# A change to a kernel

A Trainium2 kernel in raw Bass. Each change is traced through the code before it is run; then its result is given, and at the end why.

## The inputs

From the reference program:

~~~python
D_MODEL = 2048
BATCH = 1
SEQ = 256
DEPTH = 1
DEC_BATCH = 8
DEC_SEQ = 1
PAST_LEN = 2048
PAGE_SIZE = 128
MIX_WIDTH = D_MODEL
GLA_WIDTH = MIX_WIDTH // 2
RWKV_WIDTH = MIX_WIDTH - GLA_WIDTH
GLA_HEADS = 4
GLA_DV = GLA_WIDTH // GLA_HEADS
GLA_DK = GLA_DV // 2
GLA_KEY_WIDTH = GLA_HEADS * GLA_DK
GLA_GATE_RANK = 16
GLA_GATE_NORMALIZER = 16.0
GLA_CHUNK = 64
RWKV_HEAD = 64
RWKV_HEADS = RWKV_WIDTH // RWKV_HEAD
RWKV_W_RANK = 64
RWKV_A_RANK = 64
RWKV_G_RANK = 128
GLA_SPLITS = (GLA_KEY_WIDTH, GLA_KEY_WIDTH, GLA_WIDTH, GLA_GATE_RANK, GLA_WIDTH)
RWKV_SPLITS = (RWKV_WIDTH, RWKV_W_RANK, RWKV_WIDTH, RWKV_WIDTH, RWKV_A_RANK, RWKV_G_RANK)
GLA_COLS = sum(GLA_SPLITS)
RWKV_COLS = sum(RWKV_SPLITS)
IN_COLS = GLA_COLS + RWKV_COLS
N_GROUPS = 4
EXPERTS_PER_GROUP = 8
TOP_K_IN_GROUP = 2
EXPERT_FF = 512
NORM_EPS = 1e-6
GLA_NORM_EPS = 1e-5
RWKV_GN_EPS = 64e-5
kernel_name = 'hymba_gla_rwkv7_hmoe_adaln'
~~~

The reference program's inputs, by name, type and shape:

~~~text
x_prompt: float32 [1, 256, 2048]
x_sample: float32 [8, 1, 2048]
state_gla: float32 [1, 8, 4, 128, 256]
state_rwkv: float32 [1, 8, 16, 64, 64]
state_shift: float32 [1, 8, 3328]
c_prompt: float32 [1, 2048]
c_sample: float32 [8, 2048]
w_ada: float32 [1, 2048, 12288]
b_ada: float32 [1, 12288]
norm_mix: float32 [1, 2048]
norm_ffn: float32 [1, 2048]
w_in: float32 [1, 2048, 6416]
gla_gate_w2: float32 [1, 16, 512]
gla_gate_b: float32 [1, 512]
gla_norm: float32 [1, 256]
rwkv_mu: float32 [1, 3328]
rwkv_w0: float32 [1, 1024]
rwkv_w2: float32 [1, 64, 1024]
rwkv_a0: float32 [1, 1024]
rwkv_a2: float32 [1, 64, 1024]
rwkv_g2: float32 [1, 128, 1024]
rwkv_k_k: float32 [1, 1024]
rwkv_k_a: float32 [1, 1024]
rwkv_r_k: float32 [1, 16, 64]
rwkv_gn_w: float32 [1, 1024]
rwkv_gn_b: float32 [1, 1024]
w_out: float32 [1, 2048, 2048]
w_router_group: float32 [1, 2048, 4]
w_router_expert: float32 [1, 2048, 32]
w_exp_gate: float32 [1, 4, 8, 2048, 512]
w_exp_up: float32 [1, 4, 8, 2048, 512]
w_exp_down: float32 [1, 4, 8, 512, 2048]
norm_final: float32 [2048]
w_ada_final: float32 [2048, 4096]
b_ada_final: float32 [4096]
~~~

## The kernel

This version passes the check below. Parts that the changes do not touch are left out, as marked.

~~~python
from contextlib import ExitStack
import numpy as np
import concourse.bass as bass
from concourse import mybir
F32 = mybir.dt.float32
F32R = mybir.dt.float32r
I32 = mybir.dt.int32
ALU = mybir.AluOpType
ACT = mybir.ActivationFunctionType
AX = mybir.AxisListType
P = 128
D = 2048
KD = D // P
NP_ = 256
NS = 8
NT = NP_ + NS
TC = NP_ // P
COND = 1 + NS
CPAD = 32
# ... lines 20 to 35 left out
STEPS = 6
# ... lines 37 to 45 left out
def hymba_layer(nc, x_prompt, x_sample, state_gla, state_rwkv, state_shift, c_prompt, c_sample,
# ... lines 47 to 52 left out
    with ctx:
        sems = {}
        def S(name):
            if name not in sems:
                sems[name] = ctx.enter_context(nc.semaphore(name))
            return sems[name]
# ... lines 59 to 252 left out
        IN_DEST = [*range(24), TWA, TG7, *range(TK7, TK7 + 8), *range(TR, TR + 8), *range(TV7, TV7 + 8)]
# ... lines 254 to 285 left out
        def wide_slot(step):
            return ring[:, step % 3 * 2 * RING:(step % 3 + 1) * 2 * RING]
# ... lines 288 to 317 left out
        def _(sp):
            def ada_load(sec):
                src = ada_src(sec)
                for i in range(8):
                    rnd, s = 2 * sec + i // 4, i % 4
                    if rnd > 0:
                        sp.wait_ge(S("ring_free"), MIX_SLOTS * (rnd - 1) + s + 1)
                    sp.dma_start(slot(s).rearrange("p (k c) -> p k c", c=D), src[:, 2 * i:2 * i + 2, :])\
                        .then_inc(S(f"ring_full{s}"), 16)
            sp.dma_start(c_row[0:1, :], c_prompt).then_inc(S("c_in"), 16)
            sp.dma_start(c_row[1:COND, :], c_sample).then_inc(S("c_in"), 16)
            ada_load(M_SH1)
            ada_load(M_SC1)
            def in_load(u, parts):
                if u < 3:
                    sp.wait_ge(S("ring_free"), 13 + u)
                else:
                    sp.wait_ge(S("in_ps"), 2 * (u - 3) + 2)
                w = slot(u % 3).rearrange("p (k c) -> p k c", c=256)
                for at, col, width in parts:
                    sp.dma_start(w[:, :, at:at + width], w_in[0, :, col:col + width].rearrange("(k p) c -> p k c", p=P))\
                        .then_inc(S(f"ring_full{u % 3}"), 16)
            def in_unit(u):
                if u < 12:
                    in_load(u, [(0, u * 256 + (GATE_RANK if u >= 8 else 0), 256)])
                elif u == 12:
                    in_load(12, [(0, GCOLS + 1024, RD), (RD, GCOLS + 3136, RD), (P, GCOLS + 3200, P)])
                else:
                    first, col = ((13, 1088), (17, 0), (21, 2112))[(u - 13) // 4]
                    in_load(u, [(0, GCOLS + col + (u - first) * 256, 256)])
            def early_load(j):
                if j >= 3:
                    sp.wait_ge(S("r2_free"), j - 2)
                sec, k = 2 + j // KD, j % KD
                sp.dma_start(early_slot(j), w_ada[0, k * P:(k + 1) * P, sec * D:(sec + 1) * D])\
                    .then_inc(S(f"r2_full{j % 3}"), 16)
            for u in range(3):
                in_unit(u)
            for j in range(3):
                early_load(j)
            for t in range(1, 45):
                if t % 2:
                    in_unit((t + 5) // 2)
                if t < len(EARLY_PER_TILE):
                    for j in range(early_from(t), early_from(t + 1)):
                        if j + 3 < EARLY:
                            early_load(j + 3)
            def ada_load2(weights, sec, at, peeled=0, pieces=range(PIECES)):
                for i in pieces:
                    s = R2_SLOTS[i % 3]
                    if i < peeled:
                        sp.wait_ge(S("in_ps"), (IN_TILES - 4, IN_TILES - 2, IN_TILES)[i])
                    else:
                        before = i - 3 if i >= 3 else (-2, -1, -3)[i]
                        sp.wait_ge(S("r2_free"), EARLY + (sec - 4) * PIECES + before + 1)
                    src = weights[:, bass.ds(at * D, D)].rearrange("(k p) c -> p k c", p=P)
                    sp.dma_start(slot(s).rearrange("p (k c) -> p k c", c=D), src[:, 2 * i:2 * i + 2, :])\
                        .then_inc(S(f"r2_full{s}"), 16)
            ada_load2(w_ada[0], 4, 4, peeled=3, pieces=range(5))
            sp.wait_ge(S("so_evac"), 7)
            for tile, part, col, width in SHIFT_PARTS:
                at = tile * P + part
                sp.dma_start(ss_prompt[0, :, col:col + width], shift_out[0:1, at:at + width]).then_inc(S("ss_out"), 16)
                sp.dma_start(ss_sample[0, :, col:col + width], shift_out[1:COND, at:at + width])\
                    .then_inc(S("ss_out"), 16)
            ada_load2(w_ada[0], 4, 4, pieces=range(5, PIECES))
            ada_load2(w_ada[0], 5, 5)
            ada_load2(w_ada_final, 6, 0)
            ada_load2(w_ada_final, 7, 1)
            def out_load(i):
                s = out_slot(i)
                if i >= 4:
                    sp.wait_ge(S("out_ps"), 2 * (i - 4) + 2)
                elif s == 3:
                    sp.wait_ge(S("rs_out"), 16 * RD // SI)
                    sp.wait_ge(S("ys_row"), RD // SI)
                    sp.wait_ge(*once("sr_ps"))
                else:
                    sp.wait_ge(S("r2_free"), EARLY + 3 * PIECES + (6, 7, 8)[i])
                sp.dma_start(slot(s).rearrange("p (k c) -> p k c", c=256),
                             w_out[0, :, i * 256:(i + 1) * 256].rearrange("(k p) c -> p k c", p=P))\
                    .then_inc(S(f"ring_full{s}"), 16)
            for i in range(8):
# ... lines 401 to 408 stand in the diff
                else:
                    sp.wait_ge(S("out_ps"), KD)
# ... lines 411 to 422 stand in the diff
            sp.wait_ge(*once("cap_ready"))
            count = sp.value_load(most[0:1, 0:1], min_val=0, max_val=NP_)
            with sp.If(count > CAP):
                with sp.Fori(1, PASSES) as ps:
                    with sp.Fori(0, NPAIRS) as i:
                        for step in range(STEPS):
                            expert_load(i, step, ps * (NPAIRS * STEPS) + i * STEPS + (step - 2))
            for b in (0, 1, 2, 3, 4, 5, 6, 7):
                if b in END_DVE:
                    sp.wait_ge(S("yo_d"), END_DVE.index(b) + 1)
                else:
                    sp.wait_ge(S("yo_p"), END_ACT.index(b) + 1)
                cols = slice((b // 2) * BANK, (b // 2 + 1) * BANK)
                sp.dma_start(y_prompt[0, (b % 2) * P:(b % 2 + 1) * P, cols], y_tok[:, b % 2, cols]).then_inc(S("y_out"), 16)
            sp.wait_ge(S("yo_d"), len(END_DVE))
            sp.wait_ge(S("yo_p"), len(END_ACT))
            sp.dma_start(y_sample[:, 0, :].rearrange("b (k d) -> (b k) d", d=P), ys_all).then_inc(S("y_out"), 16)
            sp.wait_ge(S("y_out"), 144)
        @block.gpsimd
        def _(pool):
            link = Chain(pool, "consts")
            link(pool.memset(ident[:], 0.0))
            link(pool.memset(bones[:], 0.0))
            link(pool.memset(ones[:], 1.0))
            link(pool.memset(head_at[:], 0.0))
            link(pool.memset(gla_at[:], 0.0))
            pool.iota(idx_f, pattern=[[1, P]], base=0, channel_multiplier=0).then_inc(S("iotas"), 1)
            pool.iota(idx_p, pattern=[[0, P]], base=0, channel_multiplier=1).then_inc(S("iotas"), 1)
            link(pool.affine_select(out=ident[:], in_=ident[:], compare_op=ALU.not_equal, fill=1.0, base=0,
                                    pattern=[[-1, P]], channel_multiplier=1))
            link(pool.affine_select(out=mstrict[:], in_=ones[:], compare_op=ALU.is_gt, fill=0.0, base=0,
                                    pattern=[[1, P]], channel_multiplier=-1))
            for h in range(2):
                r = slice(RD * h, RD * h + RD)
                link(pool.memset(bones[r, r], 1.0))
                link(pool.memset(head_at[r, 14 + h:15 + h], 1.0))
            link(pool.memset(gla_at[:, GLA_H - 1:GLA_H], 1.0))
            assert link.n == N_CONSTS
            for tile, part, col, width in SHIFT_PARTS:
                at = tile * P + part
                pool.dma_start(shift_row[:, at:at + width], state_shift[0, :, col:col + width])\
                    .then_inc(S("shift_in"), 16)
            pool.dma_start(gl_w, w_in[0, :, D:D + GATE_RANK].rearrange("(k p) c -> p k c", p=P)).then_inc(S("shift_in"), 16)
            def gs_load(j):
                h, a = j // 2, j % 2
                pool.dma_start(gs[j % 4], state_gla[0, 4 * a:4 * a + 4, h].rearrange("b k v -> k b v"))\
                    .then_inc(S(f"gs_in{j % 4}"), 16)
            pool.wait_ge(*once("gst_ps"))
            for j in range(4):
                gs_load(j)
            pool.wait_ge(*once("gst_evac"))
            pool.dma_start(sg_prompt[0, 0].rearrange("h k v -> k h v"), sg_new).then_inc(S("state_out"), 16)
            for j in range(8):
                h, a = j // 2, j % 2
                pool.wait_ge(S("gs_s"), j + 1)
                pool.dma_start(sg_sample[0, 4 * a:4 * a + 4, h].rearrange("b k v -> k b v"), gs[j % 4])\
                    .then_inc(S(f"gs_out{j % 4}"), 16)
                if j >= 1 and j + 3 < 8:
                    pool.wait_ge(S("gs_om"), j)
                    pool.wait_ge(S(f"gs_out{(j - 1) % 4}"), 16)
                    gs_load(j + 3)
            def masks_apart():
                mlink = Chain(pool, "consts", N_CONSTS)
                mlink(pool.tensor_copy(lm[CH:P, :, 0:CH], lm[CH:P, :, CH:P]))
                for h in range(2):
                    r = slice(CH * h, CH * h + CH)
                    for a, op in enumerate((ALU.is_gt, ALU.is_ge)):
                        mlink(pool.affine_select(out=lm[r, a, CH:P], in_=ones[r, 0:CH], compare_op=op, fill=0.0, base=0,
                                                 pattern=[[1, CH]], channel_multiplier=-1))
                mlink(pool.memset(mturn, 0.0))
                odd = ceye.rearrange("p (m a) -> p m a", a=2)[:, :, 1:2]
                mlink(pool.tensor_copy(mturn.rearrange("p (m a) -> p m a", a=2)[:, :, 0:1], odd))
                mlink(pool.tensor_copy(spread_to.rearrange("p (h d) -> p h d", d=RD),
                                       ident[0:RH, 0:RH].unsqueeze(2).to_broadcast([RH, RH, RD])))
                assert mlink.n == N_CONSTS + N_MASKS
            pool.wait_ge(S("gs_kv"), 8)
            pool.dma_start(wa2[0:RD, :], rwkv_w2[0]).then_inc(S("low_rank_in"), 16)
            pool.dma_start(wa2[RD:P, :], rwkv_a2[0]).then_inc(S("low_rank_in"), 16)
            pool.wait_ge(S("lv_sel"), LEVELS + 1)
            masks_apart()
# ... lines 503 to 511 left out
            for first, last in ((0, 7), (7, 14), (14, 16)):
                at = (pj_flat[:, TWA * NT:TWA * NT + 252], pj_flat[:, TGL * NT:TGL * NT + 252], rstd[:, 0:72])[first // 7]
                at = at.rearrange("p (k c) -> p k c", c=NG + NEXP)
                rows = slice(first * P, last * P)
# ... lines 516 to 533 left out
            STEPS = 20
# ... lines 535 to 613 left out
            for i, b in enumerate(END_ACT):
                pool.wait_ge(S("yo_a"), i + 1)
                dst, row, _ = y_end(b)
                pool.tensor_tensor(dst, dst, row, ALU.add).then_inc(S("yo_p"), 1)
        @block.scalar
        def _(act):
# ... lines 620 to 630 left out
            for g, group in enumerate(rows):
                at = 0
                for v in group:
# ... lines 634 to 638 left out
                    else:
                        n = v.shape[0] // P
# ... lines 641 to 679 left out
            def evac(t):
                act.wait_ge(S("in_ps"), t + 1)
                src, d = pb[t % 2][:, 0:NT], IN_DEST[t]
                if t >= GLA_TILES:
                    act.activation(pj[:, d, :], src, ACT.Identity, scale=om_mu[:, d - TR:d - TR + 1])
                    act.copy(so_raw[:, d - TR, :], src[:, NP_ - 1:NT]).then_inc(S("ev_a"), 1)
                elif t % 2 == 0:
                    act.activation(pj[:, d, :], src, ACT.Identity, scale=GLA_DK ** -0.5 if t < TK else 1.0)\
# ... lines 688 to 807 left out
            def rate_out(first, n):
                for i in range(first, first + n):
                    t = i % 8
                    act.wait_ge(S("rs_ps"), i + 1)
                    dst, at = ((t0, V_W0), (rb, V_A0))[i // 8]
                    act.activation(dst[:, t, :], pb[2 + i % 4][:, 0:NT], ACT.Sigmoid, bias=vecs[:, at + t:at + t + 1])\
                        .then_inc(S("rs_evac"), 1)
            def decay(x, src, scale):
                return act.activation(x[:, :, 0:NP_], src[:, :, 0:NP_], ACT.Exp, scale=scale)
# ... lines 817 to 873 left out
            for v, src in ((0, rr), (2, rk), (3, rv), (4, ra), (5, rb)):
                last = act.copy(sv[:, :, v, :], src[:, :, NP_:NT])
# ... lines 876 to 892 left out
            def eight(bank):
                return pb[bank][:].rearrange("p (j n) -> p j n", n=CH)
            P_BANKS = (0, 2)
            for c in range(NCH):
# ... lines 897 to 901 left out
                def turned_out(i, dst, bank):
                    act.wait_ge(S("ck_v"), c * 3 + (i + 1))
                    act.copy(dst, eight(bank)).then_inc(S("ck_ve"), 1)
# ... lines 905 to 1006 left out
            def moe_gather_out(ga, b, bank):
                act.wait_ge(S("m_ga"), ga + (b + 1))
                for j in range(4):
                    k = 4 * b + j
                    last = act.activation(own(xg[:, k:k + 1, :]),
                                          own(pb[bank][:, j * P:(j + 1) * P].rearrange("p (k s) -> p k s", s=P)),
                                          ACT.Identity, bias=shx[:, k, 0:1])
                last.then_inc(S("m_xga"), 1)
            def moe_pair(t, ga):
                def gate_out(e):
                    act.wait_ge(S("m_step"), t * STEPS + STEP_GATE[e] + 1)
                    act.activation(sg2[:, e], pb[0][:, e * 256:(e + 1) * 256], ACT.Silu).then_inc(S("m_sg"), 1)
                def hidden_out(e):
# ... lines 1020 to 1022 left out
                    act.copy(hid_t[SLOT:P, e], turned[:, 1]).then_inc(S("m_ht"), 1)
                def down_out(e):
                    for n in range(2):
                        if n == 0:
                            act.wait_ge(S("m_yb"), t * 2 + e + 1)
                        else:
                            act.wait_ge(S("m_step"), t * STEPS + STEP_DOWN[e] + 1)
# ... lines 1030 to 1074 left out
            for b in END_ACT:
                act.wait_ge(S("yo_ps"), b + 1)
                dst, _, c = y_end(b)
                rows = dst.shape[0]
                act.activation(dst, pb[END_BANKS[b % 6]][0:rows, :], ACT.Identity, scale=ms_tok[0:rows, c:c + 1])\
                    .then_inc(S("yo_a"), 1)
        @block.vector
        def _(dve):
# ... lines 1083 to 1120 left out
            def ada(sec):
                n = sec
                dve.wait_ge(S("ada_tr"), n + 1)
                src = pb[6][:].rearrange("p (j g r) -> p g j r", j=4, g=4)[:, :, :, 0:COND]
                dst = mod[:, bass.ds(sec, 1)].rearrange("p o (g j) r -> p (o g) j r", g=4)
                b = vecs[:, bass.ds(sec * KD + V_ADA, KD)].rearrange("p (g j) -> p g j", g=4)
                dve.tensor_tensor(dst, src, b.unsqueeze(3).to_broadcast([P, 4, 4, COND]), ALU.add)\
# ... lines 1128 to 1154 left out
            def evac(t):
                src, d = pb[t % 2], IN_DEST[t]
                if t >= GLA_TILES:
# ... lines 1158 to 1162 left out
                    dve.scalar_tensor_tensor(out=pj[:, d, 1:NP_], in0=src[:, 0:NP_ - 1], scalar=mu, in1=pj[:, d, 1:NP_],
                                             op0=ALU.mult, op1=ALU.add).then_inc(S("ev_d"), 1)
                elif t % 2:
                    dve.wait_ge(S("in_ps"), t + 1)
                    dve.tensor_scalar(pj[:, d, :], src[:, 0:NT], GLA_DK ** -0.5 if t < TK else 1.0, None, ALU.mult)\
# ... lines 1168 to 1223 left out
            def level_select(l):
                dve.wait_ge(S("lv_ps"), l + 1)
                src = [pb[2 + 2 * (l % 2) + i][:].rearrange("p (h n) -> p h n", n=P) for i in range(2)]
                if l == 0:
                    dve.tensor_copy(at0[:, :, P:NP_], src[0]).then_inc(S("lv_sel"), 1)
# ... lines 1229 to 1231 left out
                dve.copy_predicated(at0[:, :, 0:P], m, src[0])
                dve.copy_predicated(at1, m, src[1]).then_inc(S("lv_sel"), 1)
# ... lines 1234 to 1290 left out
            for a in range(2):
                first = CPAD - NS + 4 * a
                last = dve.tensor_reduce(one_row[:, a:a + 1], ident[:, first:first + 3 * (CPAD + 1) + 1:CPAD + 1], axis=AX.X, op=ALU.add)
# ... lines 1294 to 1398 left out
            def over(m, *lead):
                for _ in lead:
                    m = m.unsqueeze(1)
                return m.to_broadcast([P, *lead, m.shape[-1]])
# ... lines 1403 to 1406 left out
            def sums(bank, g):
                n = g.stop - g.start
                return pb[bank][:, 0:8 * n].rearrange("p (t n) -> p t n", n=n)
# ... lines 1410 to 1413 left out
            def gn_centre(n, bank):
                g = GROUPS[n]
                dve.wait_ge(S("gn_ps"), gn_step(n, 0))
                dve.scalar_tensor_tensor(out=y8[:, :, g], in0=sums(bank, g), scalar=-1.0 / RD, in1=y8[:, :, g],
                                         op0=ALU.mult, op1=ALU.add).then_inc(S("gn_dve"), 1)
            def gn_variance(n, bank):
                g = GROUPS[n]
                dve.wait_ge(S("gn_ps"), gn_step(n, 1))
                dve.tensor_scalar(rb[:, :, g], sums(bank, g), 1.0 / RD, GN_EPS, ALU.mult, ALU.add).then_inc(S("gn_dve"), 1)
            def gn_finish(n, bank):
# ... lines 1424 to 1435 left out
                dve.tensor_tensor(y8[:, :, g], y8[:, :, g], sums(bank, g), ALU.mult).then_inc(S("gn_dve"), 1)
            for c in range(NCH):
                def masked(hf, dst, bank, count):
                    dve.wait_ge(S("ck_g"), c * 3 + (hf + 1))
                    both = mboth.unsqueeze(1).to_broadcast([P, 4, 2, CH])
                    dve.tensor_tensor(dst[:, 4 * hf:4 * hf + 4], pb[bank][:].rearrange("p (j a n) -> p j a n", a=2, n=CH),
# ... lines 1442 to 1552 left out
            for c, bank in enumerate(MS_BANKS):
                m = P if c != TC else NS
                dve.wait_ge(S("ms_ps"), 2 + c)
                dst = ms_tok[0:m, c:c + 1] if c <= TC else rs_own
                last = dve.tensor_scalar(dst, pb[bank][0:m, 0:1 if c <= TC else NS], 1.0 / D, EPS, ALU.mult, ALU.add)
# ... lines 1558 to 1620 left out
            def moe_gather_out(ga, b, bank):
                dve.wait_ge(S("m_ga"), ga + (b + 1))
                dve.tensor_tensor(own(xg[:, 4 * b:4 * b + 4, :]), own(pb[bank][:].rearrange("p (k s) -> p k s", s=P)),
# ... lines 1624 to 1632 left out
            def moe_pair(t, i, n, ga, first=False):
                def hidden(e):
                    dve.wait_ge(S("m_sg"), t * 2 + e + 1)
                    dve.wait_ge(S("m_step"), t * STEPS + STEP_UP[e] + 1)
# ... lines 1637 to 1645 left out
                if not first:
# ... lines 1647 to 1660 left out
            def moe_dve(ps):
# ... lines 1662 to 1675 left out
                if isinstance(ps, int):
                    counts["dve"] = dve.value_load(most[0:1, 0:1], min_val=0, max_val=NP_)
                    moe_pair(0, 0, 0, 0, first=True)
# ... lines 1679 to 1725 left out
            for b in END_DVE:
# ... lines 1727 to 1729 left out
                dst, row, c = y_end(b)
                w = dst.shape[1]
                dve.scalar_tensor_tensor(out=dst, in0=pb[END_BANKS[b % 6]][:, 0:w], scalar=ms_tok[:, c:c + 1],
                                         in1=row, op0=ALU.mult, op1=ALU.add).then_inc(S("yo_d"), 1)
        @block.tensor
        def _(pe):
# ... lines 1736 to 1780 left out
            def x_turn(q):
                for k in range(4 * q, 4 * q + 4):
                    if k >= 4:
                        pe.wait_ge(S("xT_evac"), k - 3)
                    bank = pb[2 + k % 4]
                    for c in range(TC):
                        pe.transpose(bank[:, c * P:(c + 1) * P], x_tok[:, c, k * P:(k + 1) * P], ident[:])
                    pe.transpose(bank[:, NP_:NT], x_row[:, k * P:(k + 1) * P], ident[0:NS, 0:NS]).then_inc(S("xT_ps"), 1)
# ... lines 1789 to 1822 left out
            def project(out, hi, lo, first=0, end=KD, as_split=False):
                for k in range(first, end):
# ... lines 1825 to 1830 left out
            def in_tile(t, between=None):
# ... lines 1832 to 1835 left out
                elif t >= 2:
                    pe.wait_ge(S("ev_d" if m else "ev_a"), t // 2)
                out, hi, lo = pb[m][:, 0:NT], w_hi[:, m], weight_tile(ring_r, in_slot(t), m)
                if between is not None:
# ... lines 1840 to 1893 left out
            def low_rank(first, n):
                for i in range(first, first + n):
# ... lines 1896 to 2045 left out
            def head_rows(bank, src, tiles=range(8)):
                for t in tiles:
                    last = pe.matmul(pb[bank][0:RH, 0:NT], head_at[:, 14 - 2 * t:14 - 2 * t + RH], src[:, t, :],
                                     start=(t == 0), stop=(t == 7))
                return last
            def spread(bank, to, rows, t):
                return pe.matmul(pb[bank][:, 0:NT], to[:, t * P:(t + 1) * P], rows, start=True, stop=True)
# ... lines 2053 to 2070 left out
            def head_sums(src, ps_sem, free_sem, base=0, banks=(0, 1, 2, 3)):
                n = len(banks)
                for t in range(8):
                    if t >= n:
                        pe.wait_ge(S(free_sem), base + t - n + 1)
                    pe.matmul(pb[banks[t % n]][:, 0:NT], bones[:], src[:, t, :], start=True, stop=True)\
# ... lines 2077 to 2098 left out
            def whole(bank, src, g):
                n = g.stop - g.start
                return pe.matmul(pb[bank][:, 0:8 * n], bones[:], src[:, :, g], start=True, stop=True)
            def gate(n, bank):
                g = GROUPS[n]
                w = g.stop - g.start
                for t in range(8):
                    last = pe.matmul(pb[bank][:, t * w:(t + 1) * w], g2[:, t * P:(t + 1) * P], pj[:, TG7, g], start=True, stop=True)
# ... lines 2107 to 2144 left out
            for c in range(NCH):
# ... lines 2146 to 2171 left out
                def turned(i, src, bank):
                    for j in ALL:
                        for r in HEADS:
                            last = pe.matmul(pb[bank][r, j * CH:(j + 1) * CH], src[r, j, now], ceye[r, :], start=True, stop=True)
# ... lines 2176 to 2180 left out
                for hf in range(2):
                    for x, bank in zip((rb, rk), G_BANKS[hf]):
                        for j in HALF[hf]:
                            for r in HEADS:
                                last = pe.matmul(pb[bank][r, (j - 4 * hf) * P:(j - 4 * hf + 1) * P], x[r, j, now],
# ... lines 2186 to 2302 left out
            def out_tile(t, first=0, end=KD):
                return project(pb[t % 4][:, 0:NT], w_hi[:, t % 2], weight_tile(ring_r, out_slot(t // 2), t % 2), first, end)
# ... lines 2305 to 2318 left out
                for c in range(TC):
                    pe.transpose(pb[7][:, c * P:(c + 1) * P], u_mid[k % 2][:, c * P:(c + 1) * P], ident[:])
                pe.transpose(pb[7][0:NS, NP_:NP_ + P], u_mid[k % 2][:, NP_:NT], ident[:]).then_inc(S("h2t_ps"), 1)
            def mid_sums(x, start):
                tokens = [x[:, 0:P], x[:, P:NP_], x[:, NP_:NT]]
                for c in range(3):
                    m = P if c < TC else NS
                    last = pe.matmul(pb[MS_BANKS[c]][0:m, 0:1], tokens[c], ones[:, 0:1], start=start, stop=not start)
                    if not start:
                        last.then_inc(S("ms_ps"), 1)
                last = pe.matmul(pb[MS_BANKS[3]][:, 0:NS], ones[:], tokens[TC], start=start, stop=not start)
                if not start:
                    last.then_inc(S("ms_ps"), 1)
            for t in range(KD):
                if t >= 2:
                    x_turn_again(t)
                    pe.wait_ge(S("w_lo_d"), t - 1)
                if t >= 4:
                    pe.wait_ge(S("x1"), t - 3)
                if t == KD - 1:
                    out_tile(t, 0, 8)
                    mid_logits(t - 1)
                    mid_turn(t - 1)
                    pe.wait_ge(S("sq_acc"), KD - 1)
                    pe.wait_ge(S("xT_evac"), 2 * KD)
                    pe.wait_ge(S("x1"), KD - 2)
                    mid_sums(sq_acc, True)
                out_tile(t, 8 if t < 2 or t == KD - 1 else 0).then_inc(S("out_ps"), 1)
                if 1 <= t < KD - 1:
                    mid_logits(t - 1)
                    mid_turn(t - 1)
            pe.wait_ge(S("sq_mid"), KD)
            mid_sums(sq_mid[(KD - 1) % 2], False)
            mid_logits(KD - 1).then_inc(once("lg_ps")[0], 1)
            mid_turn(KD - 1)
            pe.wait_ge(*once("lg_evac"))
            for c in range(3):
                rows = P if c < TC else NS
                last = pe.transpose(pb[2][0:rows, c * 36:(c + 1) * 36], lg_t[:, c * P:c * P + rows], ident[0:36, 0:36])
            last.then_inc(once("lgt_ps")[0], 1)
            def sh_turn(b):
                if b >= 4:
                    pe.wait_ge(S("sh_evac"), b - 3)
                    last = pe.transpose(pb[3 + b % 4][:, 0:P], shs_in, ident[:])
                else:
                    for j in range(4):
                        last = pe.matmul(pb[3 + b % 4][:, j * P:(j + 1) * P],
                                         mod[:, M_SHF, 4 * b + j, 0:1].to_broadcast([P, P]), ident[:], start=True, stop=True)
                last.then_inc(S("sh_ps"), 1)
            pe.wait_ge(S("x1"), KD)
            pe.wait_ge(*once("ms_ready"))
            for b in range(2):
                sh_turn(b)
            pe.wait_ge(S("h2t_evac"), KD)
            for k in range(KD):
                last = pe.transpose(pb[0][:, 128 + k * NS:128 + (k + 1) * NS], hs_tok[:, k, :], ident[0:NS, 0:NS])
            last.then_inc(once("hsx_ps")[0], 1)
            for b in range(2, 4):
                sh_turn(b)
            pe.wait_ge(*once("routed"))
            m = [wide[:, c].rearrange("p g e -> p (g e)") for c in range(TC)]
            pe.matmul(pb[1][:, 0:NEXP], mstrict[:], m[0], start=True, stop=True)
            pe.matmul(pb[1][:, NEXP:2 * NEXP], ones[:], m[0], start=True, stop=False)
            pe.matmul(pb[1][:, NEXP:2 * NEXP], mstrict[:], m[1], start=False, stop=True)
            pe.matmul(pb[1][:, 2 * NEXP:3 * NEXP], ones[:], m[0], start=True, stop=False)
            pe.matmul(pb[1][:, 2 * NEXP:3 * NEXP], ones[:], m[1], start=False, stop=True).then_inc(once("rk_ps")[0], 1)
            pe.wait_ge(*once("cap_ready"))
            def moe_gather(b, bank):
                for j in range(4):
                    k = 4 * b + j
                    for c in range(TC):
                        pe.matmul(pb[bank][:, j * P:(j + 1) * P], h_lo[:, c, k, :], disp_r[:, c, :], start=(c == 0), stop=False)
                        last = pe.matmul(pb[bank][:, j * P:(j + 1) * P], h_hi(c, k), disp_r[:, c, :], start=False, stop=(c == TC - 1))
                last.then_inc(S("m_ga"), 1)
            def moe_scatter(t, ks):
                for k in ks:
                    if k >= 4:
                        pe.wait_ge(S("m_add"), (t - 1) * KD + (k - 3))
                    out = pb[2 + k % 4][:, 0:NT]
                    pe.matmul(out, y_lo[:, k * P:(k + 1) * P], pwt, start=True, stop=False)
# ... lines 2399 to 2405 stand in the diff
                        last = pe.matmul(pb[bank][SLOT * h:SLOT * h + SLOT, e * 256:(e + 1) * 256],
                                         xg[:, k, SLOT * e:SLOT * e + SLOT], w[:, k, h * 256:(h + 1) * 256],
# ... lines 2408 to 2422 stand in the diff
                last.then_inc(S("m_hp"), 1)
            def moe_places(i):
                for c in range(TC):
                    pe.matmul(pb[6][:, 0:2], disp_r[:, c, :].bitcast(F32), comb[:, c, bass.ds(i * 2, 2)], start=(c == 0), stop=False)
                pe.matmul(pb[6][:, 0:2], own_slot, comb[0:NS, TC, bass.ds(i * 2, 2)], start=False, stop=True)
                for c in range(TC):
                    last = pe.transpose(pb[7][:, c * P:(c + 1) * P], disp_r[:, c, :].bitcast(F32), ident[:])
                last.then_inc(S("m_wt"), 1)
            def moe_pair(t, i, n, xg_out, first=False):
                moe_full(t, 0)
                pe.wait_ge(S("m_xga"), xg_out + 1)
                if first:
                    moe_gather(1, FIRST_BANKS[1])
                    moe_in(0, 0, 0, 0, 4)
                    pe.wait_ge(S("sh_evac"), 4)
# ... lines 2438 to 2444 stand in the diff
                    pe.wait_ge(*once("shs_in_ready"))
                    sh_turn(4)
                    pe.wait_ge(S("m_xgd"), xg_out + 2)
                    moe_in(0, 0, 0, 12, KD)
                else:
                    pe.wait_ge(S("m_xgd"), xg_out + 1)
                    moe_in(0, 0, 0, 0, 8)
                    pe.wait_ge(S("m_yl"), t * 8)
                    moe_scatter(t, range(0, 4))
                    pe.wait_ge(S("m_xga"), xg_out + 2)
                    pe.wait_ge(S("m_xgd"), xg_out + 2)
# ... lines 2456 to 2466 stand in the diff
                moe_full(t, 2)
                pe.wait_ge(S("m_sg"), t * 2 + 1)
                moe_in(2, 1, 0, 0, 7)
                pe.wait_ge(S("m_hid"), t * 2 + 1)
# ... lines 2471 to 2485 stand in the diff
                pe.wait_ge(S("m_sg"), t * 2 + 2)
                pe.wait_ge(S("m_hid"), t * 2 + 2)
                moe_gather(1, GATHER_BANKS[1])
                moe_turn(1)
# ... lines 2490 to 2498 stand in the diff
                    pe.wait_ge(S("h_low_out"), 2)
                    moe_gather(0, FIRST_BANKS[0])
                    counts["pe"] = pe.value_load(most[0:1, 0:1], min_val=0, max_val=NP_)
                    moe_pair(0, 0, 0, 0, first=True)
                    with pe.Fori(1, NPAIRS) as i:
                        moe_pair(i, i, i, i * 2)
                else:
                    pe.wait_ge(S("m_hid"), ps * NPAIRS * 2)
                    pe.wait_ge(S("m_yl"), ps * NPAIRS * 8)
                    pe.wait_ge(S("m_xga"), ps * XG)
                    pe.wait_ge(S("m_xgd"), ps * XG)
                    for b in range(4):
                        moe_gather(b, AGAIN_BANKS[b])
                    with pe.Fori(0, NPAIRS) as i:
                        moe_pair(ps * NPAIRS + i, i, ps * 17 + i, ps * XG + i * 2)
            moe_pe(0)
            count = counts["pe"]
            with pe.If(count > CAP):
                with pe.Fori(1, PASSES) as ps:
                    moe_pe(ps)
                pe.wait_ge(S("m_yl"), PASSES * NPAIRS * 8)
            def last_scatter(k):
                pe.wait_ge(S("m_yl"), NPAIRS * 8 - 3 + k // 4)
                if k >= 3:
                    pe.wait_ge(S("m_done"), k - 2)
                out = pb[LAST_BANKS[k % 3]][:, 0:NT]
                pe.matmul(out, y_lo[:, k * P:(k + 1) * P], pwt, start=True, stop=False)
                pe.matmul(out, y_hi[:, k * P:(k + 1) * P], pwt, start=False, stop=True).then_inc(S("m_last"), 1)
            def last_sums(x, start, stop):
                for c in range(TC):
                    last = pe.matmul(pb[SUM_BANKS[c]][:, c:c + 1], x[:, c * P:(c + 1) * P], ones[:, 0:1], start=start, stop=stop)
                return last
            def last_quad(j):
                pe.wait_ge(S("sq_quad"), 3 * j + 3)
                last_sums(sq_quad[:, j], j == 0, False)
            def last_squares(k):
                pe.wait_ge(S("sq_end"), k + 1)
                return last_sums(sq_end[:, k, 0:NP_], False, k == KD - 1)
            def last_turn(b):
                q, c = (b // 2, b % 2) if b < 8 else (b - 8, TC)
                if c == TC:
                    pe.wait_ge(*once("u_s"))
                else:
                    pe.wait_ge(S("u_act"), 4 * q + 4)
                if b >= 6:
                    before = b - 6
                    if before in END_DVE:
                        pe.wait_ge(S("yo_d"), END_DVE.index(before) + 1)
                    else:
                        pe.wait_ge(S("yo_a"), END_ACT.index(before) + 1)
                if c == TC:
                    last = pe.transpose(pb[END_BANKS[b % 6]][:, 0:P], us_all, ident[:])
                else:
                    for j in range(4):
                        last = pe.transpose(pb[END_BANKS[b % 6]][:, j * P:(j + 1) * P], u_end[:, 4 * q + j, c * P:(c + 1) * P], ident[:])
                last.then_inc(S("yo_ps"), 1)
            for k in range(KD):
                last_scatter(k)
                if k in (8, 9):
                    last_turn(k - 8)
                if k == 12:
                    pe.wait_ge(S("m_yl"), NPAIRS * 8)
                    last_turn(2)
                if k in (7, 11):
                    last_quad(k // 4 - 1)
            last_quad(2)
            for k in range(12, KD):
                last = last_squares(k)
            last.then_inc(once("rs_ps_end")[0], 1)
            pe.wait_ge(S("m_done"), KD)
            last_turn(3)
            last_turn(4)
            pe.wait_ge(*once("sqs_wide"))
            pe.wait_ge(*once("rs_sum"))
            pe.matmul(pb[7][:, TC:3], sqs_all, ones[:, 0:1], start=True, stop=True).then_inc(once("rss_ps")[0], 1)
            for b in range(5, 9):
                last_turn(b)
N_VEC = 2 + 11 + 7 + 1
N_CONSTS = 12
N_MASKS = 8
# ... lines 2579 to 2582 left out
def kernel(**inputs):
# ... lines 2584 to 2587 left out
    for name, value in inputs.items():
        a = np.ascontiguousarray(value)
        arrays[f"in_{name}"] = a
        args[name] = nc.dram_tensor(f"in_{name}", a.shape, mybir.dt.from_np(a.dtype), kind="ExternalInput").ap()
    for name, shape in _OUTS:
        args[name] = nc.dram_tensor(f"out_{name}", shape, F32, kind="ExternalOutput").ap()
# ... lines 2594 to 2597 left out
~~~

## The check

Each version is built for the chip and then run in the instruction-level simulator with its race detector on. The run must end, and the outputs must be finite and agree with the reference within bounds. A version can fail by a data race, a semaphore race, a deadlock, NaN or inf, wrong values, a read of memory that it has not written, or a refusal by the build. The simulator fills memory that was never written with NaN and refuses most reads of bytes that still belong to an earlier tile.

## Change 1, to the kernel above

~~~diff
--- before.py
+++ after.py
@@ -401,8 +401,10 @@
                 out_load(i)
             sp.wait_ge(*once("sr_ps"))
             sp.wait_ge(S("ck_s"), 2 * NCH)
-            def expert_load(pair, step, freed=None):
-                if freed is not None:
+            def expert_load(pair, step, freed=None, early=None):
+                if early is not None:
+                    sp.wait_ge(S("m_half"), early)
+                elif freed is not None:
                     sp.wait_ge(S("m_step"), freed)
                 elif step == 0:
                     sp.wait_ge(S("out_ps"), 12)
@@ -411,12 +413,21 @@
                 w, e = [(w, e) for w, steps in ((w_exp_gate, STEP_GATE), (w_exp_up, STEP_UP), (w_exp_down, STEP_DOWN))
                         for e, at in enumerate(steps) if at == step][0]
                 src = w[0].rearrange("g e a b -> (g e) a b")[bass.ds(pair * 2 + e, 1)].rearrange("o (p k) f -> p (o k) f", p=P)
-                sp.dma_start(wide_slot(step).rearrange("p (k f) -> p k f", f=src.shape[2]), src)\
-                    .then_inc(S(f"m_full{step % 3}"), 16)
+                dst = wide_slot(step).rearrange("p (k f) -> p k f", f=src.shape[2])
+                half = src.shape[1] // 2
+                if early is not None:
+                    sp.dma_start(dst[:, 0:half], src[:, 0:half]).then_inc(S("m_early"), 16)
+                    sp.wait_ge(S("m_step"), freed)
+                    sp.dma_start(dst[:, half:], src[:, half:]).then_inc(S(f"m_full{step % 3}"), 16)
+                elif step == STEPS - 1:
+                    sp.dma_start(dst[:, 0:half], src[:, 0:half]).then_inc(S("m_part"), 16)
+                    sp.dma_start(dst[:, half:], src[:, half:]).then_inc(S(f"m_full{step % 3}"), 16)
+                else:
+                    sp.dma_start(dst, src).then_inc(S(f"m_full{step % 3}"), 16)
             for step in range(3):
                 expert_load(0, step)
             for step in range(3, STEPS):
-                expert_load(0, step, step - 2)
+                expert_load(0, step, step - 2, step - 2 if step < STEPS - 1 else None)
             with sp.Fori(1, NPAIRS) as i:
                 for step in range(STEPS):
                     expert_load(i, step, i * STEPS + (step - 2))
@@ -2399,7 +2410,7 @@
                     pe.matmul(out, y_hi[:, k * P:(k + 1) * P], pwt, start=False, stop=True).then_inc(S("m_sc"), 1)
             def moe_full(t, step):
                 pe.wait_ge(S(f"m_full{step % 3}"), (t * 2 + step // 3 + 1) * 16)
-            def moe_in(step, e, bank, k0, k1):
+            def moe_in(step, e, bank, k0, k1, early=False):
                 w = wide_slot(step).rearrange("p (k f) -> p k f", f=FF)
                 for k in range(k0, k1):
                     for h in range(2):
@@ -2408,15 +2419,18 @@
                                          start=(k == 0), stop=(k == KD - 1))
                 if k1 == KD:
                     last.then_inc(S("m_step"), 1)
-            def moe_down(step, e):
+                elif early:
+                    last.then_inc(S("m_half"), 1)
+            def moe_down(step, e, cs):
                 w = wide_slot(step).rearrange("p (k f) -> p k f", f=D)
                 for n in range(2):
-                    for c in range(4):
+                    for c in cs:
                         for h in range(2):
                             at = (2 * n + h) * BANK
                             last = pe.matmul(pb[2 + 2 * e + n][SLOT * h:SLOT * h + SLOT, :], hid_t[:, e, c, :],
                                              w[:, c, at:at + BANK], start=(c == 0), stop=(c == 3))
-                    last.then_inc(S("m_step" if n else "m_yb"), 1)
+                    if cs[-1] == 3:
+                        last.then_inc(S("m_step" if n else "m_yb"), 1)
             def moe_turn(e):
                 for c in range(4):
                     last = pe.transpose(pb[6][0:SLOT, c * P:(c + 1) * P], sg_in_rows[:, e, c, :], ident[:])
@@ -2438,7 +2452,7 @@
                     pe.wait_ge(S("h_low_out"), 5)
                     moe_gather(2, FIRST_BANKS[2])
                     pe.wait_ge(S("m_xgd"), xg_out + 1)
-                    moe_in(0, 0, 0, 4, 8)
+                    moe_in(0, 0, 0, 4, 8, early=True)
                     moe_gather(3, FIRST_BANKS[3])
                     pe.wait_ge(S("m_xga"), xg_out + 2)
                     moe_in(0, 0, 0, 8, 12)
@@ -2456,11 +2470,13 @@
                     moe_in(0, 0, 0, 8, KD)
                     moe_scatter(t, range(4, 8))
                 moe_full(t, 1)
-                moe_in(1, 0, 1, 0, 6)
-                if not first:
+                if first:
+                    moe_in(1, 0, 1, 0, 8, early=True)
+                    moe_in(1, 0, 1, 8, 11)
+                else:
+                    moe_in(1, 0, 1, 0, 6)
                     moe_scatter(t, range(8, 12))
-                moe_in(1, 0, 1, 6, 11)
-                if not first:
+                    moe_in(1, 0, 1, 6, 11)
                     moe_scatter(t, range(12, KD))
                 moe_places(i)
                 moe_in(1, 0, 1, 11, KD)
@@ -2471,15 +2487,27 @@
                 moe_in(2, 1, 0, 7, 8)
                 moe_turn(0)
                 moe_in(2, 1, 0, 8, KD)
-                moe_full(t, 3)
+                if first:
+                    pe.wait_ge(S("m_early"), 16)
+                else:
+                    moe_full(t, 3)
                 pe.wait_ge(S("m_ht"), t * 2 + 1)
                 if first:
                     pe.wait_ge(S("sh_evac"), 5)
                 else:
                     pe.wait_ge(S("m_add"), (t - 1) * KD + KD)
-                moe_down(3, 0)
-                moe_full(t, 4)
-                moe_in(4, 1, 1, 0, KD)
+                if first:
+                    moe_down(3, 0, (0, 1))
+                    moe_full(t, 3)
+                    moe_down(3, 0, (2, 3))
+                    pe.wait_ge(S("m_early"), 32)
+                    moe_in(4, 1, 1, 0, 8)
+                    moe_full(t, 4)
+                    moe_in(4, 1, 1, 8, KD)
+                else:
+                    moe_down(3, 0, range(4))
+                    moe_full(t, 4)
+                    moe_in(4, 1, 1, 0, KD)
                 pe.wait_ge(S("m_wte"), t + 1)
                 pe.wait_ge(S("m_dp"), n + 2)
                 moe_gather(0, GATHER_BANKS[0])
@@ -2490,9 +2518,11 @@
                 moe_gather(2, GATHER_BANKS[2])
                 pe.wait_ge(S("m_xga"), xg_out + 3)
                 moe_gather(3, GATHER_BANKS[3])
+                pe.wait_ge(S("m_part"), (t + 1) * 16)
+                pe.wait_ge(S("m_ht"), t * 2 + 2)
+                moe_down(5, 1, (0, 1))
                 moe_full(t, 5)
-                pe.wait_ge(S("m_ht"), t * 2 + 2)
-                moe_down(5, 1)
+                moe_down(5, 1, (2, 3))
             def moe_pe(ps):
                 pe.wait_ge(S("m_dp"), ps * 17 + 1)
                 if isinstance(ps, int):
~~~

### Trace

1. Hunks in order.
 - SP `expert_load`: gains `early`, and a wait on the new semaphore `m_half`. Steps 3 and 4 of pair 0 become two half loads, the first counted on the new `m_early`, the second on `m_full0` or `m_full1`. Step 5 of every pair is split over the new `m_part` and `m_full2`. The buffers are the three `wide_slot` thirds of `ring`.
 - PE `moe_in`: gains `early`, which increments `m_half`.
 - PE `moe_down`: gains `cs`, a choice of `c`, with its increments gated on `cs[-1] == 3`; its banks are 2 + 2e + n.
 - `moe_pair`, step 0: `early=True` on k 4 to 8 when first.
 - `moe_pair`, step 1: split at 8 and 11 when first; otherwise the old order.
 - `moe_pair`, steps 3 and 4: waits on `m_early` at 16 and 32, with the halves interleaved when first.
 - `moe_pair`, step 5: a wait on `m_part`, then c 0,1, then `moe_full`, then c 2,3.

2. Does the early half of step 3 overwrite weights still being read? Step 3 goes to `wide_slot(0)`, which holds step 0. PE reads step 0 with f = 512, so k 0 to 7 cover elements 0 to 4095 of a row. Step 3 is a down matrix with f = 2048 and four rows, because `moe_down` uses c 0 to 3; `half` is 2, so `dst[:, 0:half]` is elements 0 to 4095. The wait is `m_half` >= 1, raised by the last matmul of `moe_in(0, 0, 0, 4, 8, early=True)`. The Trainium skill (TensorE page) states that MATMULs start and complete in program order, so k 0 to 7 are all finished. The second half then waits `m_step` >= 1, raised at k = 15. The bytes agree exactly.

3. The same question for step 4 in `wide_slot(1)`. Step 1 is read there; `moe_in(1, 0, 1, 0, 8, early=True)` raises `m_half` to 2 after k = 7, elements 0 to 4095. Step 4 has 16 rows of 512, half = 8, elements 0 to 4095. SP waits `m_half` >= 2 (early = step - 2 = 2), then `m_step` >= 2 for the rest, which is step 1's end. This overwrite is ordered too.

4. Can SP and PE block each other? SP order: loads 0, 1, 2; `m_half` >= 1; step 3 low; `m_step` >= 1; step 3 high; `m_half` >= 2; step 4 low; `m_step` >= 2; step 4 high; `m_step` >= 3; step 5 low and high. PE raises `m_half` 1, `m_step` 1, `m_half` 2, `m_step` 2 and `m_step` 3 using steps 0 to 2 only, before its first `m_early` wait. No cycle arises.

5. Does the split `moe_down` still accumulate correctly? For e = 0, c 0,1 runs over n = 0 (bank 2) and n = 1 (bank 3), then c 2,3 returns to bank 2 with start false. `start=(c == 0)` hits each bank and each `SLOT` half once per group; the n groups lie in different banks, and the h halves start at partition rows 0 and `SLOT`, as in the old loop. `m_yb` and `m_step` are raised only when `cs[-1]` is 3, which holds for (2, 3) and for `range(4)`. One increment each per call pair, so the counts are as before.

6. Is hidden data read early? `m_ht` at t * 2 + 1 precedes the first `moe_down(3, 0, (0, 1))`, and `m_ht` at t * 2 + 2 precedes `moe_down(5, 1, (0, 1))`. The bank 2 and 3 guards, `sh_evac` >= 5 and `m_add`, still stand before the first call. These close.

7. Is `m_part` unambiguous? It gets 16 per pair. For pair i the load waits `m_step` >= 6i + 3, which PE raises at the end of step 2 of pair i, after it has waited `m_part` >= 16i for pair i - 1. Thus only one `m_part` transfer is outstanding at any wait, and the overflow passes use the same function with t continuing. `m_full2` likewise holds one outstanding transfer for step 5.

8. `m_full0` and `m_full1`: the high half of step 3 is issued after `m_step` >= 1, which follows PE's own `moe_full(t, 0)` on 16, so 32 can only be that half. Step 4's high half follows `m_step` >= 2 and `moe_full(t, 1)`. These are clean.

9. Is `m_early` equally clean? Two transfers raise it: step 3 low and step 4 low, each `.then_inc(S("m_early"), 16)`. PE waits 16 before `moe_down(3, 0, (0, 1))`, and 32 before `moe_in(4, 1, 1, 0, 8)`. Between issuing the two, SP waits only `m_step` >= 1 and `m_half` >= 2, both raised by matmuls of steps 0 and 1. Neither wait depends on step 3 low having landed, and SP never waits on `m_early`.

10. Is there some other order at PE's wait? PE passes step 1's k = 7, then the rest of step 1, then all of step 2, and only then waits `m_early` >= 16. By then `m_half` is 2 and step 4 low may already be in flight together with step 3 low. Both come from the same SP queue, but the Trainium skill (DMA page) says completion is not FIFO per issuing engine, and that two in-flight DMAs sharing a semaphore let a wait pass before the earlier one has fully landed, since the later one's engine completions fill the count. So 16 can be met by a mixture of the two, or by step 4 low alone.

11. What would that permit? `moe_down(3, 0, (0, 1))` reads elements 0 to 4095 of `wide_slot(0)`, which step 3 low may still be writing. The `moe_full(t, 3)` wait comes after that call. The wait on 32 is sound, being the full total; the wait on 16 is not.

12. Weighing: the slot overwrites, accumulation and other counts hold. The ambiguous wait follows from the program structure on every schedule, since no edge orders the second `m_early` increment after the first or after the wait on 16. The consequent unordered read of slot 0 is the same defect seen from the data side. The forecast is that the detector reports the semaphore `m_early` first.

Verdict before the run: it fails with a semaphore race (chance of passing: 6 in 100).

### Result

The version failed with a semaphore race.

~~~text
SemaphoreRace: PE (I-11178) waits for semaphore $122 m_early >= 16, which can be met by SP (I-299) (incremented it to 16) and also by SP (I-303) (incremented it to 32): on hardware the wait may pass after either.
~~~

## Trying a fix

Step 10 found it. PE's `m_early` >= 16 is the first printed wait; SP I-299 is the low load of step 3, and SP I-303, reaching 32, that of step 4. Each load needs its own semaphore, which keeps both early loads in flight.

~~~diff
--- before.py
+++ after.py
@@ -417,5 +417,5 @@
                 half = src.shape[1] // 2
                 if early is not None:
-                    sp.dma_start(dst[:, 0:half], src[:, 0:half]).then_inc(S("m_early"), 16)
+                    sp.dma_start(dst[:, 0:half], src[:, 0:half]).then_inc(S(f"m_early{step % 3}"), 16)
                     sp.wait_ge(S("m_step"), freed)
                     sp.dma_start(dst[:, half:], src[:, half:]).then_inc(S(f"m_full{step % 3}"), 16)
@@ -2489,5 +2489,5 @@
                 moe_in(2, 1, 0, 8, KD)
                 if first:
-                    pe.wait_ge(S("m_early"), 16)
+                    pe.wait_ge(S("m_early0"), 16)
                 else:
                     moe_full(t, 3)
@@ -2501,5 +2501,5 @@
                     moe_full(t, 3)
                     moe_down(3, 0, (2, 3))
-                    pe.wait_ge(S("m_early"), 32)
+                    pe.wait_ge(S("m_early1"), 16)
                     moe_in(4, 1, 1, 0, 8)
                     moe_full(t, 4)
~~~

Only steps 3 and 4 of pair 0 take the early branch, so `m_early0` and `m_early1` each receive one increment of 16, and each PE wait can be met by one load only. The patch takes one semaphore more, and the left-out lines hide how many are in use, though `m_early` had only number 122 of 256. A fault in another split load could still show, but `m_part`, `m_half` and the `m_full` counts recount cleanly. Chance of passing: 90 in 100.

The patched version passed the check.

The run confirms that separate semaphores clear the race; the patched version was not run on a chip. The patch cures the fault and gives up no overlap, only one more semaphore. "Each load needs its own semaphore" holds for keeping both loads in flight while PE waits for step 3's low load alone: an SP wait on `m_early` before step 4's low load would also order them. No other printed place needs mending. No run tested a hunk alone.

## Why change 1 failed

The deciding rule, from the Trainium skill's DMA page, is that with two DMAs in flight on one semaphore the later one's engine completions can fill the earlier one's count. The page reports stale reads of this kind on trn2. Before the change, step 3 counted on `m_full0` and step 4 on `m_full1`, and the next load on `m_full0` waited for `m_step` >= 4, which PE raises only after its wait for step 3.

The trace in hindsight. The forecast was right. Steps 9 and 10 decided it: no wait on `m_early` separates the two transfers, and PE's first wait comes after `m_half` has reached 2.

One clause of step 10 goes too far on the chip: "or by step 4 low alone". Both halves span 128 partitions, so each uses all 16 engines of SP's row, and an engine's strongly ordered increment for step 4 follows its earlier one for step 3. Sixteen from step 4 alone would thus mean 32 in all. The real danger is the mixture, such as two increments from each of eight engines, while the other eight have not landed their shares of step 3.

The patched version's pass agrees with steps 2 to 8 for the simulator and the inputs that were run, since those lines stand there unchanged. Whether the overflow passes ran is not shown.

To carry over. When DMAs share a semaphore and a wait takes less than their full total, check that each increment which the wait does not count is ordered after the wait or after the increments that it counts. Issue order on one DMA queue gives neither, and reaching the first DMA's count then does not prove that its data has landed.
